# A change to a kernel

A Trainium2 kernel in raw Bass. Each change is traced through the code before it is run; then its result is given, and at the end why.

## The inputs

From the reference program:

~~~python
D_MODEL = 1024
BATCH = 1
SEQ = 512
DEPTH = 2
DEC_BATCH = 8
DEC_SEQ = 1
PAST_LEN = 1024
PAGE_SIZE = 128
N_EVEN = (DEPTH + 1) // 2
N_ODD = DEPTH // 2
D_FF = 2816
EPS = 1e-6
CONV_CH = D_MODEL // 2
CONV_W = 31
SB_HEADS = 8
SB_HEAD_DIM = (D_MODEL // 2) // SB_HEADS
SB_QBLOCK = 128
SB_BIAS_INIT = -8.0
M_D_INNER = 2 * D_MODEL
M_HEAD_DIM = 64
M_HEADS = M_D_INNER // M_HEAD_DIM
M_GROUPS = 4
M_HPG = M_HEADS // M_GROUPS
M_D_STATE = 128
M_CONV_W = 4
M_CONV_DIM = M_D_INNER + 2 * M_GROUPS * M_D_STATE
M_CHUNK = 128
M_IN = M_D_INNER + M_CONV_DIM + M_HEADS
AB_IN = 2 * CONV_CH + 3 * SB_HEADS * SB_HEAD_DIM
AB_MIX = CONV_CH + SB_HEADS * SB_HEAD_DIM
kernel_name = 'stickbreak_conformer_mamba2_hybrid_step'
F32 = jnp.float32
~~~

The reference program's inputs, by name, type and shape:

~~~text
x_prompt: float32 [1, 512, 1024]
x_sample: float32 [8, 1, 1024]
cache_sb_k: float32 [1, 80, 128, 8, 64]
cache_sb_v: float32 [1, 80, 128, 8, 64]
state_conv_a: float32 [1, 8, 30, 512]
state_mamba_conv: float32 [1, 8, 3, 3072]
state_ssm: float32 [1, 8, 32, 64, 128]
page_table: int32 [8, 8]
ffn1_norm: float32 [2, 1024]
ffn1_gate: float32 [2, 1024, 2816]
ffn1_up: float32 [2, 1024, 2816]
ffn1_down: float32 [2, 2816, 1024]
mix_norm: float32 [2, 1024]
ffn2_norm: float32 [2, 1024]
ffn2_gate: float32 [2, 1024, 2816]
ffn2_up: float32 [2, 1024, 2816]
ffn2_down: float32 [2, 2816, 1024]
final_norm: float32 [1024]
ab_in_proj: float32 [1, 1024, 2560]
conv_a_w: float32 [1, 31, 512]
conv_a_b: float32 [1, 512]
conv_a_ln_g: float32 [1, 512]
conv_a_ln_b: float32 [1, 512]
sb_beta_bias: float32 [1, 8]
ab_out_proj: float32 [1, 1024, 1024]
m_in_proj: float32 [1, 1024, 5152]
m_conv_w: float32 [1, 4, 3072]
m_conv_b: float32 [1, 3072]
m_dt_bias: float32 [1, 32]
m_A_log: float32 [1, 32]
m_D: float32 [1, 32]
m_norm: float32 [1, 2048]
m_out_proj: float32 [1, 2048, 1024]
~~~

## The kernel

This version passes the check below. Parts that the changes do not touch are left out, as marked.

~~~python
from contextlib import ExitStack
import concourse.bass as bass
from concourse import mybir
F32 = mybir.dt.float32
F32R = mybir.dt.float32r
I32 = mybir.dt.int32
ALU = mybir.AluOpType
ACT = mybir.ActivationFunctionType
AX = mybir.AxisListType
P = 128
class Chain:
    def __init__(self, eng, sem):
# ... lines 13 to 17 left out
def bass_trunk(nc, d, o):
    _, T, DM = d["x_prompt"].shape
    B = d["x_sample"].shape[0]
    NT = T + B
    H2 = NT // 2
    KB = DM // P
# ... lines 24 to 28 left out
    NTT = T // P
# ... lines 30 to 32 left out
    _, NPHYS, PAGE, NH, DH = d["cache_sb_k"].shape
    HD = NH * DH
    NPG = d["page_table"].shape[1]
    MH = d["m_A_log"].shape[1]
    MDI = d["m_norm"].shape[1]
    MP, MN = d["state_ssm"].shape[3:]
    MCW, MCD = d["m_conv_w"].shape[1:]
    MG = (MCD - MDI) // (2 * MN)
    HPG = MH // MG
    GB = MDI // MG // P
    EPS = 1e-6
    assert PAGE == P and MN == P and HD == CCH == 4 * P and GB == 4 and MP == DH == 64 and KB == 8 and H2 % 2 == 0
# ... lines 45 to 53 stand in the diff
    N_F = [2 * 0, NS_FFN + NS_A, 2 * NS_FFN + NS_A, 3 * NS_FFN + NS_A + NS_M]
    N_A = NS_FFN
    N_M = 3 * NS_FFN + NS_A
    N_END = 4 * NS_FFN + NS_A + NS_M
    FFN_W = [("ffn1", 0), ("ffn2", 0), ("ffn1", 1), ("ffn2", 1)]
    with ExitStack() as top:
        def sb_in(stack, name, shape, dt=F32):
            return stack.enter_context(nc.sbuf_tensor(name, shape, dt))
# ... lines 62 to 65 left out
        xT = sb("xT", [P, KB, NT])
        hh = sb("hh", [P, KB, NT], F32R)
        hl = sb("hl", [P, KB, NT], F32R)
        raw = sb("raw", [P, 2, 2048])
        wh = sb("wh", [P, 2, 2048], F32R)
        wl = sb("wl", [P, 2, 2048], F32R)
# ... lines 72 to 78 left out
        vec = sb("vec", [P, NV1])
        cwv = sb("cwv", [P, CW * CB])
        mwv = sb("mwv", [P, MCW * MCD // P])
        V_NORM = {("ffn1", 0): 0, ("ffn1", 1): KB, ("mix", 0): 2 * KB, ("mix", 1): 3 * KB,
                  ("ffn2", 0): 4 * KB, ("ffn2", 1): 5 * KB, ("final", 0): 6 * KB}
        V_CB, V_LG, V_LB = 7 * KB, 7 * KB + CB, 7 * KB + 2 * CB
        V_MB = 7 * KB + 3 * CB
        V_MN = V_MB + MCD // P
        PS = top.enter_context(nc.psum_tensor("PS", [P, 8, 512], F32))
# ... lines 88 to 90 left out
        w_ready = sem("w_ready")
        w_used = sem("w_used")
# ... lines 93 to 160 left out
        def split_hi(act, n, p, half, cols=2048):
            act.wait_ge(landed[p], 32 * half + 32)
            act.wait_ge(w_used, n + 1)
            act.activation(wh[:, p, 0:cols], raw[:, p, 0:cols], ACT.Copy).then_inc(w_hi, 1)
        def split_lo(dve, n, p, cols=2048):
            dve.wait_ge(w_hi, n + 1)
            dve.tensor_tensor(wl[:, p, 0:cols], raw[:, p, 0:cols], wh[:, p, 0:cols].bitcast(F32),
                              ALU.subtract).then_inc(w_ready, 1)
        def hi_static(act, n):
            if n < N_END:
                split_hi(act, n, n % 2, n // 2, slot_cols(n))
        def lo_static(dve, n):
            if n < N_END:
                split_lo(dve, n, n % 2, slot_cols(n))
        def slot_cols(n):
            return sum(a.shape[1] * a.shape[2] for a, _ in slot_parts(n))
        def mm3(pe, outs, w, k0, nk, rh, rl, m=P, before=None):
            ins = None
            for k in range(nk):
                if before:
                    before(k)
                c = w(k)
                for a, (x, y) in enumerate(((wh, rh), (wh, rl), (wl, rh))):
                    for half, out in enumerate(outs):
                        ins = pe.matmul(out, x[:, k0, c:c + m], y[:, k, half * H2:(half + 1) * H2],
                                        start=k == 0 and a == 0, stop=k == nk - 1 and a == 2)
            return ins
        def halves2(ap):
            return ap.rearrange("p u (h c) -> p (u h) c", h=2)
        def halves(ap):
            return ap.rearrange("p (h c) -> p h c", h=2)
        ssum = sb("ssum", [P, NT])
        sqr = sb("sqr", [P, NT])
        sdev = sb("sdev", [P, NT])
        rstd = sb("rstd", [P, NT])
# ... lines 196 to 206 left out
        def norm_sum(pool, i, j):
            pool.wait_ge(norm_acc, i * (KB + 1) + 1 + j)
            pool.tensor_tensor(sqr[:, :], xT[:, j, :], xT[:, j, :], ALU.mult).then_inc(norm_sq, 1)
            pool.wait_ge(norm_sq, i * KB + 1 + j)
            pool.tensor_tensor(ssum[:, :], ssum[:, :], sqr[:, :], ALU.add).then_inc(norm_acc, 1)
        def norm_split_hi(act, col, j):
            act.activation(hh[:, j, :], xT[:, j, :], ACT.Copy, scale=vec[:, bass.ds(col + j, 1)]).then_inc(norm_hi, 1)
        def norm_split_lo(dve, i, col, j):
            dve.wait_ge(norm_hi, i * KB + 1 + j)
            dve.scalar_tensor_tensor(out=hl[:, j, :], in0=xT[:, j, :], scalar=vec[:, bass.ds(col + j, 1)],
                                     in1=hh[:, j, :].bitcast(F32), op0=ALU.mult, op1=ALU.subtract)\
                .then_inc(norm_lo, 1)
# ... lines 219 to 239 left out
        def stage_setup(st):
# ... lines 241 to 262 left out
            def _(sp):
# ... lines 264 to 268 left out
            def _(pool):
# ... lines 270 to 280 left out
            def _(pe):
# ... lines 282 to 309 left out
            def _(dve):
# ... lines 311 to 343 left out
            def _(act):
# ... lines 345 to 382 left out
        KH = KB // 2
        A11, A12, A21, A22 = (slice(i * KH * P, (i + 1) * KH * P) for i in range(4))
        S1, S2, S4 = (slice(i * KH * P, (i + 1) * KH * P) for i in range(3))
        def stage_ffn(f):
# ... lines 387 to 389 left out
            with ExitStack() as st:
# ... lines 391 to 456 left out
                def ahead(kind, part, t, u, n):
                    if isinstance(t, int):
                        return slot_cols(n + 1 + 2 * t)
                    return 2048 if kind == "f" else FPARTS[part][1] * P
# ... lines 461 to 474 left out
                def _(sp):
# ... lines 476 to 500 left out
                def _(pool):
# ... lines 502 to 507 left out
                def _(act):
                    for phase in phases:
# ... lines 510 to 565 left out
                        def token_mix(u):
# ... lines 567 to 569 left out
                            for k in ks:
                                if u == 1 and k % 2 == 1:
                                    act.wait_ge(slot_out, S0 + 3)
                                act.activation(xw[k % 2][:, 0:2, :], halves(xT[:, k, :]), ACT.Copy,
                                               scale=vec[:, fw + k:fw + k + 1])
                                act.activation(xw[k % 2][:, 2:4, :], halves(xT[:, KH + k, :]), ACT.Copy,
                                               scale=vec[:, fw + KH + k:fw + KH + k + 1]).then_inc(t_act, 1)
# ... lines 577 to 590 left out
                    if f == 3:
# ... lines 592 to 596 left out
                        for t in (2, 3):
                            act.activation(yout[:, t, 0:DM - P], yout[:, t, 0:DM - P], ACT.Copy,
                                           scale=rstd[:, t:t + 1]).then_inc(turn_act, 1)
                        act.wait_ge(turn_tr, TR + KB)
                        act.activation(yout[0:B, NTT, 0:DM - P], yout[0:B, NTT, 0:DM - P], ACT.Copy,
                                       scale=rstd[0:B, NTT:NTT + 1])
                        act.activation(yout[0:B, NTT, lastk], PS[0:B, tok_bank(KB - 1) + 1, 0:P], ACT.Copy,
                                       scale=rstd[0:B, NTT:NTT + 1]).then_inc(turn_act, 1)
# ... lines 605 to 850 left out
        def stage_a():
# ... lines 852 to 864 left out
            with ExitStack() as st:
# ... lines 866 to 927 left out
                def between(i):
                    return [i - QS] if i in (QS, QS + 1) else []
# ... lines 930 to 1219 left out
                def _(act):
# ... lines 1221 to 1326 left out
                def _(dve):
                    ch = Chain(dve, S["d_chain"])
# ... lines 1329 to 1488 left out
                    for i in range(4):
# ... lines 1490 to 1492 left out
                        for j in range(2):
                            if j == 0:
                                dve.wait_ge(S["u0_mm"], KS + i + 1)
                            else:
                                dve.wait_ge(w_used, n + 3)
                            k = 2 * i + j
                            free = S[f"u{j}_free"]
                            dve.tensor_tensor(halves(xT[:, k, :]), halves(xT[:, k, :]), PS[:, 2 * j:2 * j + 2, 0:H2],
                                              ALU.add).then_inc(free, 1)
                    for k in range(KB):
                        dve.wait_ge(S[f"u{k % 2}_free"], KS + k // 2 + 1)
                        norm_split_lo(dve, 2, V_NORM[FFN_W[1]], k)
        def stage_m():
            N0 = N_M
            MT = MCW - 1
            NBX = MCD // P
            GC = GB * P
            TAIL = MT + B
            NR = 4
            NX = GB + 2
            FAR = -1.0e30
            with ExitStack() as st:
                zs = sb_in(st, "zs", [P, GB, NT])
                xraw = sb_in(st, "xraw", [P, 2, MT + NT])
                xcs = sb_in(st, "xcs", [P, 2, NX, NT])
                dtxe = sb_in(st, "dtxe", [P, 2, GC])
                btok = sb_in(st, "btok", [P, NTT, MN])
                cbT = sb_in(st, "cbT", [P, NTT, P])
                dec = sb_in(st, "dec", [P, 2, T])
                cdec = sb_in(st, "cdec", [P, 2, T - P])
                grs = sb_in(st, "grs", [P, NT])
# ... lines 1524 to 1529 left out
                bsr = sb_in(st, "bsr", [B, 2 * MN])
                xdt = sb_in(st, "xdt", [P, GB, B])
                ysm = sb_in(st, "ysm", [P, GB, B])
                exs = sb_in(st, "exs", [P, GB, 2 * B])
                dtT = dec[:, :, :].rearrange("p a c -> p (a c)")[0:MH, 0:NT]
                daT = cdec[:, :, :].rearrange("p a c -> p (a c)")[0:MH, 0:NT]
# ... lines 1536 to 1546 left out
                etot = sb_in(st, "etot", [P, NTT, MH])
                wend = sb_in(st, "wend", [P, NTT, MH])
                causal = btok[:, 0, :]
                hout = sqr[:, 0:GB * MN].rearrange("p (j n) -> p j n", j=GB)
                flat = xcs[:, 1, :, :].rearrange("p a c -> p (a c)")
                strows = flat[0:B * MT, 0:MCD]
                ttail = xcs[:, 0, :, :].rearrange("p a c -> p (a c)")[0:TAIL, 0:MCD]
                with ExitStack() as scan:
                    dtx = sb_in(scan, "dtx", [P, NTT, GC])
                    hT = sb_in(scan, "hT", [P, NTT, GC])
                yh = sb_in(st, "yh", [P, GB, NT], F32R)
                yl = sb_in(st, "yl", [P, GB, NT], F32R)
                names = ("st_in masks st_step u0_mm u0_free u1_free d_chain g_chain dt exa acs_done smp_exp tot dcol_in "
                         "tap0 conv_done silu_done z_done xt_tr dtx_done bt_tr bt_cp cb_mm cb_done s_mm s_done "
                         "head_bc rows_hl win_in dec_exp exp_bc cdec_c y_mm y_done exs_mm exs_cp bs_st bcs_in0 bcs_in1 bcs_in2 "
                         "xdt_done ms0 ms1 ms2 ms3 ms_new ms_prod ms_y ms_st0 ms_st1 ms_st2 ms_st3 ysq_done yms_done "
                         "ysd_done yh_done yl_done gated ho_tr ho_cp ho_st t_tr t_cp uo_mm x_final").split()
                S = SM
                S.update({n: sem("m_" + n) for n in names})
                def o_slot(g, q):
                    return M_SLOT[("out", g, q)]
                def table_units(g):
                    return [("z", g, q, j) for q in range(2 if g + 1 < MG else 1) for j in range(2)]
# ... lines 1570 to 1574 left out
                    return None if k is None else ("z", g, 1, k)
                def slot_of(unit):
# ... lines 1577 to 1583 stand in the diff
                def conv_block(g, k):
                    return g * GB + k if k < GB else MDI // P + g + (k - GB) * MG
                def ssm(ap, g):
                    return ap[g * HPG:(g + 1) * HPG].rearrange("h q n -> (h q) n").rearrange("(j p) n -> p j n", p=P)
                byh = lambda a: a.rearrange("p (h q) -> p h q", h=HPG)
                perh = lambda a: a.rearrange("p (h a) -> p h a", a=1).to_broadcast([P, HPG, MP])
                @block.sync
                def _(sp):
                    sp.wait_ge(w_used, N0 + 2)
# ... lines 1593 to 1596 left out
                    sp.dma_start(o[10][0, :, 0:MT - 1, :], d["state_mamba_conv"][0][:, 1:MT, :]).then_inc(stored, 16)
# ... lines 1598 to 1611 left out
                    def ahead(n):
                        load_static(sp, N0 + n + 2)
# ... lines 1614 to 1617 left out
                    def next_state(k):
                        sp.wait_ge(S["ms_new"], k + 1)
                        if k % B == 2:
                            load_rows(k // B, 3)
                        sp.dma_start(ssm(o[11][0, k % B], k // B), ms_b[:, k % NR, :, :])\
                            .then_inc(S[f"ms_st{k % NR}"], 16)
# ... lines 1624 to 1631 stand in the diff
                        sp.dma_start(brow[g].rearrange("(b n) -> b n", b=B), bsr[:, :]).then_inc(S["bs_st"], 16)
# ... lines 1633 to 1652 stand in the diff
                            k += 1
                        sp.wait_ge(S["ho_cp"], g + 1)
                        sp.dma_start(ssm(o[6][0, 0], g), hout[:, :, :]).then_inc(S["ho_st"], 16)
# ... lines 1656 to 1658 left out
                    sp.dma_start(o[5][0, 0], ttail[0:MT, :]).then_inc(stored, 16)
                    sp.dma_start(o[10][0, :, MT - 1, :], ttail[MT:TAIL, :]).then_inc(stored, 16)
                    n_stores[0] += 2
                @block.gpsimd
                def _(pool):
                    pool.wait_ge(w_used, N0 + 2)
                    pool.memset(causal[:, :], 0.0).then_inc(S["masks"], 1)
                    pool.memset(xraw[:, :, 0:MT], 0.0).then_inc(S["masks"], 1)
# ... lines 1667 to 1683 left out
                    for k in range(MG * B):
# ... lines 1685 to 1696 left out
                        pool.tensor_tensor(s, s, t, ALU.add).then_inc(S["ms_new"], 1)
                        pool.wait_ge(S["ms_new"], k + 1)
                        pool.tensor_tensor(t, s, cc, ALU.mult).then_inc(S["ms_prod"], 1)
                    pool.wait_ge(S["ho_st"], 16 * MG)
                    norm_zero(pool, 5)
                    for j in range(KB):
                        pool.wait_ge(S["x_final"], j + 1)
                        norm_sum(pool, 5, j)
                @block.tensor
                def _(pe):
# ... lines 1707 to 1712 left out
                    def project(unit):
                        n, j = slot_of(unit), unit[3]
                        if j == 0:
                            pe.wait_ge(w_ready, N0 + n + 3)
                        if frees(n, j) >= 1:
                            pe.wait_ge(S[f"u{j}_free"], frees(n, j))
                        ins = mm3(pe, [PS[:, 2 * j + h, 0:H2] for h in range(2)], lambda k: (j * KB + k) * P,
                                  (N0 + n) % 2, KB, hh, hl)
# ... lines 1721 to 1727 stand in the diff
                    r = B * MT
# ... lines 1729 to 1747 left out
                    pe.matmul(PS[:, 5, 0:NTT * MH], ident[:, P - 1:P].to_broadcast([P, P]),
                              ttok[:, 1, :, :].rearrange("p t h -> p (t h)"), start=True, stop=True)\
                        .then_inc(S["tot"], 1)
# ... lines 1751 to 1768 stand in the diff
                            pe.wait_ge(S["dec_exp"], i - 1)
# ... lines 1770 to 1789 left out
                    for g in range(MG):
                        xc = xcs[:, g % 2, :, :]
                        units = table_units(g)
                        def between(k):
                            if k < len(units):
                                project(units[k])
# ... lines 1796 to 1802 left out
                        def sample_rows():
                            pe.wait_ge(S["silu_done"], NX * (g + 1))
                            if g >= 1:
                                pe.wait_ge(S["dec_exp"], g * HPG)
                            else:
                                pe.wait_ge(S["tot"], 2)
                            for j in range(2):
                                ins = pe.transpose(PS[0:B, 4, j * MN:(j + 1) * MN], xc[:, GB + j, T:NT], ident[:, :])
                            pe.wait_ge(S["smp_exp"], 1)
                            for j in range(GB):
                                ins = expand(PS[:, 4, 2 * MN + j * 2 * B:2 * MN + (j + 1) * 2 * B], g * HPG + 2 * j,
                                             smp[:, :])
                            ins.then_inc(S["exs_mm"], 1)
                        def chunk_state(t):
# ... lines 1817 to 1819 left out
                            pe.matmul(PS[:, 6 + t % 2, 0:GC], btok[:, t, :], dtxe[:, t % 2, :], start=True,
                                      stop=True).then_inc(S["s_mm"], 1)
# ... lines 1822 to 1832 stand in the diff
                            pe.wait_ge(S["ho_cp"], g)
# ... lines 1834 to 1839 left out
                        for t in range(NTT):
                            ins = pe.matmul(PS[:, 7, t * P:(t + 1) * P], xc[:, GB, t * P:(t + 1) * P],
                                            xc[:, GB + 1, t * P:(t + 1) * P], start=True, stop=True)
                        ins.then_inc(S["cb_mm"], 1)
# ... lines 1844 to 1864 stand in the diff
                            if hd + 2 < HPG:
# ... lines 1866 to 1905 left out
                def _(act):
                    def first(unit):
# ... lines 1908 to 1910 left out
                        if kind == "x":
                            k = 2 * q + j
                            cb = conv_block(g, k)
                            act.wait_ge(S[f"u{j}_free"], frees(slot_of(unit), j) + 1)
                            act.activation(tails[:, cb, :], xraw[:, j, T:T + TAIL], ACT.Copy)
                            act.activation(xcs[:, g % 2, k, 0:T], xraw[:, j, 0:T], ACT.Identity,
                                           scale=mwv[:, cb:cb + 1], bias=vec[:, V_MB + cb:V_MB + cb + 1])\
                                .then_inc(S["tap0"], 1)
                    def silu(unit):
# ... lines 1920 to 1922 left out
                        for k in (2 * q, 2 * q + 1):
                            if kind == "z":
                                act.wait_ge(S[f"u{k % 2}_free"], frees(slot_of(unit), k % 2) + 1)
                                act.activation(zs[:, k, :], zs[:, k, :], ACT.Silu).then_inc(S["z_done"], 1)
                            else:
                                act.wait_ge(S["conv_done"], g * NX + k + 1)
                                act.activation(xcs[:, g % 2, k, :], xcs[:, g % 2, k, :], ACT.Silu)\
                                    .then_inc(S["silu_done"], 1)
                    def both(unit):
                        first(unit)
                        silu(unit)
                    hi_static(act, N0 + 1)
# ... lines 1935 to 1941 stand in the diff
                    act.wait_ge(S["dt"], 3)
                    act.activation(dtT[:, :], dtT[:, :], ACT.Ln, bias=1.0).then_inc(S["dt"], 1)
                    act.wait_ge(S["dt"], 6)
                    act.activation(smp[:, B:2 * B], daT[:, T:NT], ACT.Exp).then_inc(S["smp_exp"], 1)
# ... lines 1946 to 1951 left out
                    act.activation(etot[:, :, :].rearrange("p t h -> p (t h)"), PS[:, 5, 0:NTT * MH], ACT.Exp,
                                   scale=-1.0).then_inc(S["tot"], 1)
# ... lines 1954 to 1958 left out
                    def group_root(g):
                        act.wait_ge(S["yms_done"], g + 1)
                        act.activation(halves(sdev[:, :]), PS[:, 6:8, 0:H2], ACT.Sqrt, bias=epst[:, 0:1])\
                            .then_inc(S["ysd_done"], 1)
                    for g in range(MG):
                        units = table_units(g)
# ... lines 1965 to 1989 stand in the diff
                            if i >= 2:
# ... lines 1991 to 2014 left out
                        if g >= 1:
                            act.wait_ge(S["ho_st"], 16 * g)
# ... lines 2017 to 2024 left out
                        act.activation(zs[:, :, T:NT], xcs[:, g % 2, 0:GB, T:NT], ACT.Square)\
                            .then_inc(S["ysq_done"], 1)
                        if last[0] == "x":
                            first(last)
                        for k in range(GB):
                            c = V_MN + g * GB + k
                            act.activation(yh[:, k, :], xcs[:, g % 2, k, :], ACT.Copy, scale=vec[:, c:c + 1])\
                                .then_inc(S["yh_done"], 1)
                        if last[0] == "x":
                            silu(last)
                        else:
                            group_root(g)
                            for q in range(2):
                                hi_static(act, N0 + o_slot(g, q) + 1)
                        if g == MG - 1:
                            for k in range(KB):
                                act.wait_ge(S["x_final"], k + 1)
                                norm_split_hi(act, V_NORM[FFN_W[3]], k)
                @block.vector
                def _(dve):
                    ch = Chain(dve, S["d_chain"])
                    def evacuate(unit):
# ... lines 2047 to 2051 left out
                        else:
                            dve.wait_ge(w_used, N0 + n + 3)
                        ps = PS[:, 2 * j:2 * j + 2, 0:H2]
                        free = S[f"u{j}_free"]
# ... lines 2056 to 2062 left out
                        dve.tensor_tensor(halves(x[:, MT:MT + NT]), ps, halves(rstd[:, :]), ALU.mult).then_inc(free, 1)
                    def conv(unit):
# ... lines 2065 to 2071 left out
                        dve.wait_ge(S[f"u{j}_free"], frees(slot_of(unit), j) + 1)
# ... lines 2073 to 2077 left out
                        dve.wait_ge(S["tap0"], g * NX + k + 1)
                        for w in range(1, MCW):
                            ins = dve.scalar_tensor_tensor(out=out[:, 0:T], in0=x[:, w:w + T], scalar=tap(w),
                                                           in1=out[:, 0:T], op0=ALU.mult, op1=ALU.add)
                            if w < MCW - 1:
                                ch(ins)
                        ins.then_inc(S["conv_done"], 1)
# ... lines 2085 to 2092 stand in the diff
                        dve.tensor_copy(mst[:, i * 12:(i + 1) * 12, :],
                                        PS[:, 6 + i, 0:12 * r].rearrange("p (c r) -> p c r", c=12))\
# ... lines 2095 to 2100 left out
                    dve.scalar_tensor_tensor(out=dtT[:, :], in0=daT[:, :], scalar=0.0, in1=dtT[:, :], op0=ALU.max,
                                             op1=ALU.add).then_inc(S["dt"], 1)
# ... lines 2103 to 2138 left out
                    dve.tensor_copy(dcol[:, :], PS[:, 6, 0:MH // 2]).then_inc(S["dcol_in"], 1)
# ... lines 2140 to 2144 left out
                    dve.tensor_tensor(wend[:, :, :], ttok[:, 1, :, :],
                                      PS[:, 5, 0:NTT * MH].rearrange("p (t h) -> p t h", t=NTT),
                                      ALU.subtract).then_inc(S["tot"], 1)
# ... lines 2148 to 2157 left out
                    dve.wait_ge(S["tot"], 7)
# ... lines 2159 to 2188 stand in the diff
                        hs = slice(g * HPG, (g + 1) * HPG)
                        def between(k):
                            if k < len(units):
                                evacuate(units[k])
# ... lines 2193 to 2201 left out
                        def state(t):
                            i = g * NTT + t
                            dve.wait_ge(S["s_mm"], i + 1)
                            if t == 0:
                                dve.tensor_copy(hT[:, 0, :], PS[:, 6, 0:GC]).then_inc(S["s_done"], 1)
# ... lines 2207 to 2212 left out
                        def sample_y(b):
                            k = g * B + b
                            dve.wait_ge(S["ms_prod"], k + 1)
                            dve.tensor_reduce(ysm[:, :, b], ms_t[:, k % 2, :, :], AX.X, ALU.add)\
                                .then_inc(S["ms_y"], 1)
# ... lines 2218 to 2247 stand in the diff
                            dve.scalar_tensor_tensor(out=xc[:, pair, 0:T], in0=xc[:, pair, 0:T],
                                                     scalar=dcol[:, g * GB + pair:g * GB + pair + 1],
                                                     in1=PS[:, 7, :], op0=ALU.mult, op1=ALU.add)\
# ... lines 2251 to 2256 left out
                        def decays(hd):
# ... lines 2258 to 2260 left out
                                              cbT[:, :, :].rearrange("p t c -> p (t c)"), ALU.mult)
                            dve.wait_ge(S["exp_bc"], i + 1)
# ... lines 2263 to 2268 stand in the diff
                            if hd % 2 == 1:
                                pair_y(hd // 2)
                            if hd % 2 == 0 and hd >= 2 and (g < MG - 1 or hd <= 4):
# ... lines 2272 to 2299 left out
                            conv(last)
                        for k in range(GB):
                            dve.wait_ge(S["yh_done"], g * GB + k + 1)
                            c = V_MN + g * GB + k
                            dve.scalar_tensor_tensor(out=yl[:, k, :], in0=xc[:, k, :], scalar=vec[:, c:c + 1],
                                                     in1=yh[:, k, :].bitcast(F32), op0=ALU.mult, op1=ALU.subtract)\
                                .then_inc(S["yl_done"], 1)
                    group_rstd(MG - 1)
                    for q in range(2):
                        add_out(MG - 1, q)
                    norm_split_lo(dve, 5, V_NORM[FFN_W[3]], KB - 1)
        with ExitStack() as first:
# ... lines 2312 to 2318 left out
def kernel(**inputs):
# ... lines 2320 to 2331 left out
    b, ts, _ = s["x_sample"]
    ne, _, _, nh, dh = s["cache_sb_k"]
    no, _, mh, mp, mn = s["state_ssm"]
# ... lines 2335 to 2339 left out
    outs = [nc.dram_tensor(f"out_{i}_dram", sh, _mybir.dt.float32, kind="ExternalOutput").ap()
# ... lines 2341 to 2344 left out
~~~

## The check

Each version is built for the chip and then run in the instruction-level simulator with its race detector on. The run must end, and the outputs must be finite and agree with the reference within bounds. A version can fail by a data race, a semaphore race, a deadlock, NaN or inf, wrong values, a read of memory that it has not written, or a refusal by the build. The simulator fills memory that was never written with NaN and refuses most reads of bytes that still belong to an earlier tile. The race detector takes semaphore waits and drains, with what follows from them, as order. Queue order serves between TensorE's matmuls and transposes, except in the row-tile case below; on another engine it does not order a compute instruction's write after an earlier compute instruction's read, whatever the distance. It also counts as data races, when nothing orders them, two engines on one PSUM bank and 32-partition quadrant, reads included; two matmuls from different row tiles of one tiling mode into one bank and quadrant; and two Pool instructions in which different Q7 cores both read or both write the same 16 partitions, the cores being counted from each operand's start partition. A wait on an engine's compute instruction covers its earlier compute instructions. Most reads of SBUF or PSUM bytes last written under another tensor's name are refused, padding included.

## Change 1, to the kernel above

~~~diff
--- before.py
+++ after.py
@@ -45,9 +45,10 @@
     NS_FFN = NF + len(FPARTS) * KB
     NS_A = 10 + 4
     M_ORDER = [("dt", 0, 0)] + [("x", 0, q) for q in range(3)]
-    for g in range(MG):
-        M_ORDER += [("z", g, 0)] + [("out", g - 1, q) for q in range(2) if g >= 1] + [("z", g, 1)]
-        M_ORDER += [("x", g + 1, q) for q in range(3) if g + 1 < MG]
+    M_ORDER += [("z", 0, q) for q in range(2)]
+    for g in range(1, MG):
+        M_ORDER += [("x", g, q) for q in range(3)] + [("z", g, 0), ("out", g - 1, 0)]
+        M_ORDER += [("z", g, 1), ("out", g - 1, 1)] if g < MG - 1 else [("out", g - 1, 1), ("z", g, 1)]
     M_ORDER += [("out", MG - 1, q) for q in range(2)]
     M_SLOT = {unit: n for n, unit in enumerate(M_ORDER)}
     NS_M = len(M_ORDER)
@@ -1577,7 +1578,7 @@
                     kind, g, q, _ = unit
                     return M_SLOT[(kind, g, q)]
                 def frees(n, j, turn=0):
-                    return (1 - j if n >= 1 else 0) + max(n - 1, 0) + turn \
+                    return (j if n >= 1 else 0) + max(n - 1, 0) + turn \
                         + sum(1 for g in range(MG) for q in range(2) if o_slot(g, q) < n)
                 def u0s(n):
                     return sum(1 for kind, _, _ in M_ORDER[:n] if kind in ("x", "z"))
@@ -1624,8 +1625,12 @@
                         if k + NR - 1 < MG * B:
                             load_state(k + NR - 1)
                     for g in range(MG):
-                        units = [unit for unit in table_units(g) if unit[3] == 0]
-                        ahead(slot_of(units[0]))
+                        k = g * B
+                        def states(upto):
+                            for i in range(k, g * B + upto):
+                                next_state(i)
+                            return g * B + upto
+                        ahead(M_SLOT[("z", g, 0)])
                         if g >= 1:
                             ahead(o_slot(g - 1, 0))
                         sp.wait_ge(S["exs_cp"], g + 1)
@@ -1633,20 +1638,15 @@
                         sp.wait_ge(S["bs_st"], 16 * (g + 1))
                         for j in range(3):
                             load_rows(g, j)
-                        k = g * B
+                        if g < MG - 1:
+                            ahead(M_SLOT[("z", g, 1)])
                         if g >= 1:
+                            k = states(3)
                             ahead(o_slot(g - 1, 1))
-                            for _ in range(3):
-                                next_state(k)
-                                k += 1
-                        for unit in units[1:]:
-                            ahead(slot_of(unit))
                         for hd in range(HPG):
                             unit = head_unit(g, hd)
                             if unit and unit[3] == 0:
-                                while k < g * B + (min(5 + hd // 2, B) if g >= 1 else hd):
-                                    next_state(k)
-                                    k += 1
+                                k = states(min(6 + hd // 2, B) if g >= 1 else hd)
                                 ahead(slot_of(unit))
                         while k < (g + 1) * B:
                             next_state(k)
@@ -1721,7 +1721,7 @@
                         ins.then_inc(S["u0_mm"] if j == 0 else w_used, 1)
                     pe.wait_ge(w_ready, N0 + 3)
                     pe.wait_ge(slot_out, 3 * NS_FFN + 1)
-                    mm3(pe, [PS[0:MH, h, 0:H2] for h in range(2)], lambda k: k * MH, N0 % 2, KB, hh, hl, m=MH,
+                    mm3(pe, [PS[0:MH, 2 + h, 0:H2] for h in range(2)], lambda k: k * MH, N0 % 2, KB, hh, hl, m=MH,
                         before=wait_h(pe, 4)).then_inc(w_used, 1)
                     norm_mean(pe, 4, 4)
                     pe.wait_ge(S["st_in"], 64)
@@ -1751,18 +1751,21 @@
                     project(("x", 0, 1, 1))
                     project(("x", 0, 2, 0))
                     project(("x", 0, 2, 1))
-                    def project_out(g, q):
+                    def out_piece(g, q, j):
                         def yl_in(k):
                             pe.wait_ge(S["yl_done"], g * GB + k + 1)
                         n = o_slot(g, q)
-                        pe.wait_ge(w_ready, N0 + n + 3)
+                        if j == 0:
+                            pe.wait_ge(w_ready, N0 + n + 3)
+                        pe.wait_ge(S[f"u{j % 2}_free"], frees(n, j % 2, j // 2))
+                        b = 2 * (j % 2)
+                        ins = mm3(pe, [PS[:, b + h, 0:H2] for h in range(2)],
+                                  lambda k: (k * 4 + j) * P, (N0 + n) % 2, GB, yh, yl,
+                                  before=yl_in if q == 0 and j == 0 else None)
+                        ins.then_inc(S["uo_mm"] if j < 3 else w_used, 1)
+                    def project_out(g, q):
                         for j in range(4):
-                            pe.wait_ge(S[f"u{j % 2}_free"], frees(n, j % 2, j // 2))
-                            b = 2 * (j % 2)
-                            ins = mm3(pe, [PS[:, b + h, 0:H2] for h in range(2)],
-                                      lambda k: (k * 4 + j) * P, (N0 + n) % 2, GB, yh, yl,
-                                      before=yl_in if q == 0 and j == 0 else None)
-                            ins.then_inc(S["uo_mm"] if j < 3 else w_used, 1)
+                            out_piece(g, q, j)
                     def head_bc(g, hd):
                         i = g * HPG + hd
                         if hd >= 2:
@@ -1822,11 +1825,19 @@
                         between(0)
                         if g >= 1:
                             group_mean(g - 1)
-                        sample_rows()
+                            sample_rows()
                         between(1)
                         if g >= 1:
-                            for q in range(2):
-                                project_out(g - 1, q)
+                            project_out(g - 1, 0)
+                            between(2)
+                            between(3)
+                        else:
+                            sample_rows()
+                        def cover(j):
+                            if g >= 1:
+                                out_piece(g - 1, 1, j)
+                            elif j < 2:
+                                between(2 + j)
                         pe.wait_ge(S["silu_done"], NX * (g + 1))
                         if g >= 1:
                             pe.wait_ge(S["ysd_done"], g)
@@ -1844,21 +1855,23 @@
                         pe.wait_ge(S["exs_cp"], g + 1)
                         x_tokens(0)
                         x_tokens(1)
-                        between(2)
+                        cover(0)
                         pe.wait_ge(S["bt_cp"], g + 1)
                         chunk_state(0)
                         pe.wait_ge(S["cb_done"], g + 1)
                         chunk_state(1)
                         x_tokens(2)
                         x_tokens(3)
-                        between(3)
+                        cover(1)
                         pe.wait_ge(S["dtx_done"], (g + 1) * NTT)
                         head_bc(g, 0)
                         head_bc(g, 1)
                         chunk_state(2)
                         chunk_state(3)
+                        cover(2)
                         pe.wait_ge(S["s_done"], (g + 1) * NTT - 1)
                         exp_bc(g, 0)
+                        cover(3)
                         pe.wait_ge(S["s_done"], (g + 1) * NTT)
                         for hd in range(HPG):
                             i = g * HPG + hd
@@ -1935,7 +1948,7 @@
                     norm_root(act, 4, 4)
                     act.wait_ge(S["st_in"], 64)
                     act.activation(hvec[:, 3:4], hvec[:, 1:2], ACT.Exp).then_inc(S["exa"], 1)
-                    act.wait_ge(S["u0_free"], 1)
+                    act.wait_ge(S["u1_free"], 1)
                     act.activation(daT[:, :], daT[:, :], ACT.Identity, bias=hvec[:, 0:1]).then_inc(S["dt"], 1)
                     act.wait_ge(S["dt"], 2)
                     act.activation(dtT[:, :], dtT[:, :], ACT.Exp).then_inc(S["dt"], 1)
@@ -1965,25 +1978,34 @@
                         both(units[0])
                         if g >= 1:
                             group_root(g - 1)
-                        act.wait_ge(S["exs_mm"], g + 1)
+                        def sample_copy():
+                            act.wait_ge(S["exs_mm"], g + 1)
+                            if g >= 1:
+                                act.wait_ge(S["bs_st"], 16 * g)
+                                act.wait_ge(S["ms_new"], g * B)
+                            act.activation(exs[:, :, :], PS[:, 4, 2 * MN:2 * MN + GB * 2 * B]
+                                           .rearrange("p (j c) -> p j c", j=GB), ACT.Copy)
+                            act.activation(bsr[:, :], PS[0:B, 4, 0:2 * MN], ACT.Copy).then_inc(S["exs_cp"], 1)
                         if g >= 1:
-                            act.wait_ge(S["bs_st"], 16 * g)
-                            act.wait_ge(S["ms_new"], g * B)
-                        act.activation(exs[:, :, :], PS[:, 4, 2 * MN:2 * MN + GB * 2 * B]
-                                       .rearrange("p (j c) -> p j c", j=GB), ACT.Copy)
-                        act.activation(bsr[:, :], PS[0:B, 4, 0:2 * MN], ACT.Copy).then_inc(S["exs_cp"], 1)
+                            sample_copy()
                         both(units[1])
                         if g >= 1:
-                            for q in range(2):
-                                hi_static(act, N0 + o_slot(g - 1, q) + 1)
+                            hi_static(act, N0 + o_slot(g - 1, 0) + 1)
+                            for unit in units[2:]:
+                                both(unit)
+                        else:
+                            sample_copy()
                         act.wait_ge(S["bt_tr"], g + 1)
                         act.activation(btok[:, :, :], PS[:, 6, :].rearrange("p (t n) -> p t n", t=NTT), ACT.Copy)\
                             .then_inc(S["bt_cp"], 1)
                         act.wait_ge(S["cb_mm"], g + 1)
                         act.activation(cbT[:, :, :], PS[:, 7, :].rearrange("p (t c) -> p t c", t=NTT), ACT.Copy)\
                             .then_inc(S["cb_done"], 1)
-                        for unit in units[2:]:
-                            both(unit)
+                        if g >= 1:
+                            hi_static(act, N0 + o_slot(g - 1, 1) + 1)
+                        else:
+                            for unit in units[2:]:
+                                both(unit)
                         def decays(hd):
                             i = g * HPG + hd
                             act.wait_ge(S["head_bc"], i + 1)
@@ -2085,8 +2107,8 @@
                     lo_static(dve, N0 + 1)
                     norm_rstd(dve, 4)
                     dve.wait_ge(w_used, N0 + 3)
-                    dve.tensor_tensor(halves(daT[:, :]), PS[0:MH, 0:2, 0:H2], halves(rstd[0:MH, :]), ALU.mult)\
-                        .then_inc(S["u0_free"], 1)
+                    dve.tensor_tensor(halves(daT[:, :]), PS[0:MH, 2:4, 0:H2], halves(rstd[0:MH, :]), ALU.mult)\
+                        .then_inc(S["u1_free"], 1)
                     r = B * MT
                     for i in range(2):
                         dve.wait_ge(S["st_step"], 1)
@@ -2159,30 +2181,31 @@
                     def group_rstd(g):
                         dve.wait_ge(S["ysd_done"], g + 1)
                         ch(dve.reciprocal(grs[:, :], sdev[:, :]))
-                    def add_out(g, q, then={}):
+                    def add_piece(g, q, j):
                         n = o_slot(g, q)
-                        lo_static(dve, N0 + n + 1)
+                        if j == 0:
+                            lo_static(dve, N0 + n + 1)
+                        if j < 3:
+                            dve.wait_ge(S["uo_mm"], 6 * g + 3 * q + j + 1)
+                        else:
+                            dve.wait_ge(w_used, N0 + n + 3)
+                        k = 4 * q + j
+                        b = 2 * (j % 2)
+                        free, cnt = S[f"u{j % 2}_free"], frees(n, j % 2, j // 2) + 1
+                        tmp = xraw[:, j % 2, MT:MT + NT]
+                        dve.tensor_tensor(halves(tmp), PS[:, b:b + 2, 0:H2], halves(grs[:, :]), ALU.mult)\
+                            .then_inc(free, 1)
+                        dve.wait_ge(free, cnt)
+                        ins = dve.tensor_tensor(xT[:, k, :], xT[:, k, :], tmp, ALU.add)
+                        if g < MG - 1:
+                            ch(ins)
+                            return
+                        ins.then_inc(S["x_final"], 1)
+                        if k >= 1:
+                            norm_split_lo(dve, 5, V_NORM[FFN_W[3]], k - 1)
+                    def add_out(g, q):
                         for j in range(4):
-                            if j < 3:
-                                dve.wait_ge(S["uo_mm"], 6 * g + 3 * q + j + 1)
-                            else:
-                                dve.wait_ge(w_used, N0 + n + 3)
-                            k = 4 * q + j
-                            b = 2 * (j % 2)
-                            free, cnt = S[f"u{j % 2}_free"], frees(n, j % 2, j // 2) + 1
-                            tmp = xraw[:, j % 2, MT:MT + NT]
-                            dve.tensor_tensor(halves(tmp), PS[:, b:b + 2, 0:H2], halves(grs[:, :]), ALU.mult)\
-                                .then_inc(free, 1)
-                            dve.wait_ge(free, cnt)
-                            ins = dve.tensor_tensor(xT[:, k, :], xT[:, k, :], tmp, ALU.add)
-                            if g < MG - 1:
-                                ch(ins)
-                                if j in then:
-                                    then[j]()
-                                continue
-                            ins.then_inc(S["x_final"], 1)
-                            if k >= 1:
-                                norm_split_lo(dve, 5, V_NORM[FFN_W[3]], k - 1)
+                            add_piece(g, q, j)
                     for g in range(MG):
                         xc = xcs[:, g % 2, :, :]
                         units = table_units(g)
@@ -2218,30 +2241,48 @@
                         between(0)
                         if g >= 1:
                             group_rstd(g - 1)
-                        dve.wait_ge(S["exs_cp"], g + 1)
-                        dve.tensor_tensor(xdt[:, :, :], xc[:, 0:GB, T:NT], exs[:, :, 0:B], ALU.mult)\
-                            .then_inc(S["xdt_done"], 1)
+                        def sample_dt():
+                            dve.wait_ge(S["exs_cp"], g + 1)
+                            dve.tensor_tensor(xdt[:, :, :], xc[:, 0:GB, T:NT], exs[:, :, 0:B], ALU.mult)\
+                                .then_inc(S["xdt_done"], 1)
+                        def cover(j):
+                            if g >= 1:
+                                add_piece(g - 1, 1, j)
+                                if g < MG - 1:
+                                    sample_y(4 + j)
+                                else:
+                                    sample_y(2 + j)
+                            elif j < 2:
+                                between(2 + j)
+                        if g >= 1:
+                            sample_dt()
                         between(1)
                         if g >= 1:
-                            add_out(g - 1, 0, {3: lambda: sample_y(0)})
-                            add_out(g - 1, 1, {0: lambda: sample_y(1), 2: lambda: sample_y(2),
-                                               3: lambda: sample_y(3)})
+                            for j in range(4):
+                                add_piece(g - 1, 0, j)
+                                if j % 2 == 1:
+                                    sample_y(j // 2)
+                            if g < MG - 1:
+                                between(2)
+                                sample_y(2)
+                                between(3)
+                                sample_y(3)
+                        else:
+                            sample_dt()
                         dt_x(0)
                         dt_x(1)
-                        between(2)
+                        cover(0)
                         state(0)
                         dt_x(2)
                         state(1)
                         dt_x(3)
-                        between(3)
+                        cover(1)
                         state(2)
                         state(3)
-                        early = 1
-                        if g >= 1:
-                            sample_y(4)
-                            early = 5
-                        else:
+                        cover(2)
+                        if g == 0:
                             sample_y(0)
+                        early = 1 if g == 0 else B if g < MG - 1 else 6
                         dve.wait_ge(S["cb_done"], g + 1)
                         def pair_y(pair):
                             dve.wait_ge(S["y_mm"], g * HPG + 2 * pair + 2)
@@ -2263,6 +2304,7 @@
                             dve.tensor_tensor(cdec[:, i % 2, :], xc[:, GB + 1, P:T], PS[:, 6, 0:T - P],
                                               ALU.mult).then_inc(S["cdec_c"], 1)
                         decays(0)
+                        cover(3)
                         for hd in range(HPG):
                             if hd + 1 < HPG:
                                 decays(hd + 1)
~~~

### Trace

1. The hunks, in order:
   - `M_ORDER` is reordered: `z(g,1)` sits between the two `out` slots for g=1,2, and x(g) precedes z(g).
   - `frees` credits the dt unit to `u1_free` instead of `u0_free`.
   - SP: a new order of `ahead` calls and `next_state` trips.
   - PE: the dt matmul moves from banks 0,1 to 2,3. `project_out` is cut into `out_piece`. Pieces of `out(g-1,1)` move to `cover(0..3)`, among x_tokens, chunk_state and exp_bc.
   - ACT: `daT` waits on `u1_free`. `sample_copy` and the `hi_static` calls are moved.
   - DVE: dt evacuation from banks 2,3. `add_piece` replaces `add_out`, with `cover(j)` among `dt_x`, `state` and `decays`, and a new `early`.

2. Slots by hand: dt 0; x0 1-3; z0 4,5; x1 6-8; z10 9; out00 10; z11 11; out01 12; x2 13-15; z20 16; out10 17; z21 18; out11 19; x3 20-22; z30 23; out20 24; out21 25; z31 26; out3 27,28. That is 29, the old total. PE at g=1 runs z10, out00, z11, then out01 in the covers, then x2 in the heads, which agrees. At g=3 `between(2)` has no unit, out21 runs in the covers and z31 in the heads, which agrees with 25, 26.

3. Does `frees` still count right? The dt gives one free to u1 and none to u0, so frees(1,0)=0 and frees(1,1)=1. Each x or z slot gives one to each, each out slot two. For out01: frees(12,0)=0+11+1=12, from x0 3, z0 2, x1 3, z10 1, out00 2, z11 1 = 12. The count closes.

4. Are banks 2,3 free for the dt matmul? PE first passes `pe.wait_ge(slot_out, 3 * NS_FFN + 1)`. Which evacuations that count covers lies in left-out lines, so this stays open without a finding. DVE reads `PS[0:MH, 2:4, 0:H2]` after `w_used` reaches N0+3, and ACT waits `u1_free` 1 before using `daT`. The next bank-2 write, x0 with j=1, waits frees(1,1)=1.

5. Weight splitting at g=1. ACT splits 11 after z10, splits 13 by `hi_static(act, N0 + o_slot(g - 1, 1) + 1)` after the `cbT` copy. That needs `w_used` at N0+14, i.e. slot 11 finished, and PE finishes z11 before B/C work. DVE's matching low split is in `add_piece(0,1,0)`. PE has issued the `bt_tr` and `cb_mm` producers before `cover(0)`, so no circle forms.

6. SP at g=1: `ahead(11)` needs the split of slot 11, made by `add_piece(0,0,0)` before any `sample_y`. Then `states(3)` runs next_state 8, 9, 10 and loads 11, 12, 13, enough for sample_y up to b=5. The first head unit's `states` call runs next_state 11 and 12 and so loads 14 and 15 for b=6,7, with no wait on a head before it. At g=3 b=5 is state 29, loaded by next_state(26). The new `early` of 8 or 6 enters left-out lines; nothing printed contradicts it.

7. PE and DVE around the covers: PE `cover(3)` follows `exp_bc(g, 0)`, and DVE `decays(0)` precedes `cover(3)`. Piece 2 needs u0 freed by piece 0, piece 3 needs u1 freed by piece 1; both DVE pieces come earlier. No deadlock appears. Banks 0-3 used by the pieces are apart from 4-7 used by the printed state and B/C work.

8. Who owns the operands of the moved matmuls? `out_piece` reads `yh` and `yl`. The allocation reads:
   `with ExitStack() as scan:` / `dtx = sb_in(scan, "dtx", [P, NTT, GC])` / `hT = sb_in(scan, "hT", [P, NTT, GC])`, and after that block closes, `yh = sb_in(st, "yh", [P, GB, NT], F32R)` and `yl`.
   The inner stack frees dtx and hT before yh and yl are allocated, so the latter take the same bytes. dtx is 4*512*4 = 8192 bytes per partition, hT likewise. With T=512 and B=8, yh is 4*520*4 = 8320 bytes, yl the same. So yh covers all of dtx and the first 128 bytes of hT, and yl covers the rest of hT.

9. Was that sharing ordered before? Old PE ran both `project_out(g - 1, q)` before x_tokens. Old DVE ran `add_out(g - 1, 1, ...)`, whose piece 3 waits `w_used` at N0+n+3, before `dt_x(0)`. Every yh/yl read thus finished before the first dtx or hT write. The change removes that ordering.

10. New first trip, g=1. DVE's last w_used waits before `dt_x(0)` are out00 piece 3 (N0+13) and z11's j=1 evacuation (N0+14). Neither covers slot 12. Then `dt_x(0)` writes dtx[:,0,:], bytes 0..2047, which are yh[:,0,0:512]. PE meanwhile issues `x_tokens(0)`, `x_tokens(1)`, then `cover(0)` = `out_piece(0, 1, 0)`, whose k=0 rhs is yh[:,0,0:260].

11. Does a wait order those two? The piece waits w_ready for slot 12, already given by z11's low split, and u0_free at 12, given by z11's j=0 evacuation before `dt_x(0)`. `yl_in` is dropped for q=1. On the other side, dt_x can depend on the transposes, which precede the piece on PE and say nothing of its reads. The printed wait `dtx_done (g+1)*NTT` comes only after `cover(1)`. The inner waits of x_tokens are left out, but x_tokens(1) is also followed by DVE's dt_x(1), a write to bytes 2048..4095, or yh[:,0,512:520] and most of yh[:,1]; piece 0 reads yh[:,1] at k=1. The two engines touch those bytes with no order.

12. Later pieces fare worse. `cover(2)` follows the wait for all four dtx_done, so its yh reads certainly find dtx data under another name. `state(0)` similarly overwrites yl bytes through hT, while pieces 1 to 3 still read them. Had the race passed, this would be a refused read, and otherwise wrong sums.

13. Weighing: counts, slot order, SP order and bank reuse hold as far as printed. The overlay of yh/yl on dtx/hT is broken on every schedule. The earliest meeting is piece 0 of out01 against `dt_x(0)`/`dt_x(1)` at g=1, an unordered read and write. The forecast is a data race in SBUF, with the refused read of foreign bytes as the close second.

Verdict before the run: it fails with a data race (chance of passing: 4 in 100).

### Result

The version read memory that it had not written, or went out of bounds.

~~~text
RuntimeError: Attempt to read data for sbuf tensor yh (id: 111) accessed memory that's potentially conflicting with
  - dtx (line 62, 
~~~

## Trying a fix

Steps 8 to 12 found this: the message, cut after `dtx (line 62, `, names the refused `yh` read in the `out_piece` covers, whose bytes `dt_x` rewrote as `dtx`. Every piece must finish before `dt_x(0)`; space for separate tensors is not shown, so the pieces move ahead of it on both engines.

~~~diff
--- before.py
+++ after.py
@@ -1835,7 +1835,5 @@
                             sample_rows()
                         def cover(j):
-                            if g >= 1:
-                                out_piece(g - 1, 1, j)
-                            elif j < 2:
+                            if g == 0 and j < 2:
                                 between(2 + j)
                         pe.wait_ge(S["silu_done"], NX * (g + 1))
@@ -1853,4 +1851,7 @@
                                             xc[:, GB + 1, t * P:(t + 1) * P], start=True, stop=True)
                         ins.then_inc(S["cb_mm"], 1)
+                        if g >= 1:
+                            for j in range(4):
+                                out_piece(g - 1, 1, j)
                         pe.wait_ge(S["exs_cp"], g + 1)
                         x_tokens(0)
@@ -1869,8 +1870,6 @@
                         chunk_state(2)
                         chunk_state(3)
-                        cover(2)
                         pe.wait_ge(S["s_done"], (g + 1) * NTT - 1)
                         exp_bc(g, 0)
-                        cover(3)
                         pe.wait_ge(S["s_done"], (g + 1) * NTT)
                         for hd in range(HPG):
@@ -2248,5 +2247,4 @@
                         def cover(j):
                             if g >= 1:
-                                add_piece(g - 1, 1, j)
                                 if g < MG - 1:
                                     sample_y(4 + j)
@@ -2270,4 +2268,7 @@
                         else:
                             sample_dt()
+                        if g >= 1:
+                            for j in range(4):
+                                add_piece(g - 1, 1, j)
                         dt_x(0)
                         dt_x(1)
~~~

`add_piece(g - 1, 1, 3)` waits for the last piece on `w_used` before `dt_x(0)`, so no `yh` or `yl` read can follow a `dtx` or `hT` write. Slot order and `frees` stay the same. PE issues the B and C work first, so ACT reaches its `hi_static` and the low split in piece 0 does not deadlock. The sample calls keep their places. Left-out waits and the new `early` remain the main risk. Chance of passing: 77 in 100.

The patched version passed the check.

The message names only the tensors `yh` and `dtx`. That the read stands in `out_piece` follows from the printed code, and that the write is `dt_x`'s is inferred, since its body is left out. The pass bears out that the shared bytes were the fault. The patch cures it: DVE's wait for piece 3 on `w_used` now stands before `dt_x(0)` in every group after the first. It gives up the spreading of the second `out` slot's pieces among `x_tokens`, `chunk_state` and `exp_bc`, but keeps the new slot order and the other moves. The patched version was not run on a chip. No other printed place needs the same mend.

## Why change 1 failed

The rule comes from the task's check: most reads of bytes last written under another tensor's name are refused. Before the change, DVE ran the whole of `add_out(g - 1, 1, ...)`, with its closing wait on `w_used`, before `dt_x(0)`. That wait covered every `out` matmul of the group before. On a chip pieces 1 to 3 would multiply `dtx` values, and piece 0 might (not run).

The trace in hindsight. Steps 8 to 12 found the cause. The forecast went wrong in step 13, which put "a data race in SBUF" first and the refused read second. Step 12 had already said that the `yh` reads of `cover(2)` "certainly find dtx data under another name", which holds on every schedule. Step 11 showed only that `dt_x(0)` and piece 0 have no printed order. It was assumed that the detector would report that pair first. If DVE's write comes first in the simulated run, the name check refuses the PE read at once. A fault that is certain on every schedule leads over a race only where the run meets it first.

Step 6 leaves out one trip. The first head unit at g=1 runs at least `next_state` 11, 12 and 13, since the bound is `min(6 + hd // 2, B)`, and loads 14, 15 and 16. Its conclusion stands. The race that the trace named is gone from the patched version too, because the pieces end before the first `dtx` write.

To carry over. When a change moves reads later in a kernel whose tensors reuse a closed stack's bytes, list every write under the other name that now comes, or may come, before each read. If a wait makes such a write certain to come first, and no unordered pair on those bytes comes earlier in the run, expect the refused read.
